# A change to a kernel

A Trainium2 kernel in raw Bass. Each change is traced through the code before it is run; then its result is given, and at the end why.

## The inputs

From the reference program:

~~~python
D_MODEL = 2048
BATCH = 1
SEQ = 256
DEPTH = 1
HEAD_DIM = 128
A_Q_HEADS = 8
A_KV_HEADS = 2
A_GROUP = A_Q_HEADS // A_KV_HEADS
A_HALF_WINDOW = 128
B_PATTERNS = ((128, 1), (512, 4), (2048, 16))
B_GROUPS = 3
B_HEADS_PER_GROUP = 4
B_HEADS = B_GROUPS * B_HEADS_PER_GROUP
B_HALF_SPAN = 64
N_BUCKETS = 32
MAX_DISTANCE = 1024
N_ATTN_HEADS = A_Q_HEADS + B_HEADS
PEER_HEADS = 8
PEER_NKEYS = 128
PEER_EXPERTS = PEER_NKEYS * PEER_NKEYS
PEER_QDIM = 256
PEER_TOPK = 16
PEER_TOKEN_BLOCK = 128
EPS = 1e-6
A_Q_W = A_Q_HEADS * HEAD_DIM
A_KV_W = A_KV_HEADS * HEAD_DIM
B_W = B_HEADS * HEAD_DIM
B_OUT_W = B_HEADS_PER_GROUP * HEAD_DIM
IN_WIDTH = A_Q_W + 2 * A_KV_W + 3 * B_W + 2 * D_MODEL
kernel_name = "hybrid_gated_swa_dilated_peer"
_drawn_inputs = setup_inputs
def setup_inputs(seed: int = 0) -> dict:
    key = jax.random.key(seed)
    ks = jax.random.split(key, 16)
    f32 = jnp.float32
    nrm = lambda k, shape, scale: jax.random.normal(k, shape, f32) * scale
    return {
        "x": nrm(ks[0], (BATCH, SEQ, D_MODEL), 1.0),
        "rel_bias": nrm(ks[1], (N_BUCKETS, N_ATTN_HEADS), 0.5),
        "norm_mix_g": 1.0 + nrm(ks[2], (DEPTH, D_MODEL), 0.01),
        "w_in": nrm(ks[3], (DEPTH, D_MODEL, IN_WIDTH), D_MODEL ** -0.5),
        "sink_a": nrm(ks[4], (DEPTH, A_Q_HEADS), 0.5),
        "w_oa": nrm(ks[5], (DEPTH, A_Q_W, D_MODEL), A_Q_W ** -0.5),
        "w_ob": nrm(ks[6], (DEPTH, B_OUT_W, D_MODEL), B_OUT_W ** -0.5),
        "w_out": nrm(ks[7], (DEPTH, D_MODEL, D_MODEL), D_MODEL ** -0.5),
        "norm_ffn_g": 1.0 + nrm(ks[8], (DEPTH, D_MODEL), 0.01),
        "peer_wq": nrm(ks[9], (DEPTH, D_MODEL, PEER_HEADS * PEER_QDIM), D_MODEL ** -0.5),
        "peer_keys": nrm(ks[10], (DEPTH, PEER_HEADS, 2, PEER_NKEYS, PEER_QDIM // 2), (PEER_QDIM // 2) ** -0.5),
        "peer_u": nrm(ks[11], (DEPTH, PEER_EXPERTS, D_MODEL), D_MODEL ** -0.5),
        "peer_v": nrm(ks[12], (DEPTH, PEER_EXPERTS, D_MODEL), PEER_HEADS ** -0.5),
        "norm_final_g": 1.0 + nrm(ks[13], (D_MODEL,), 0.01),
    }
def setup_inputs(seed=0):
    import zlib
    import numpy as np
    out = dict(_drawn_inputs(seed))
    spreads = {}
    factors = {'norm_mix_g': 6.396, 'sink_a': 8.0, 'norm_ffn_g': 22.984, 'norm_final_g': 30.776}
    for name, (base, spread) in spreads.items():
        noise = np.random.default_rng([zlib.crc32(name.encode()), seed]).standard_normal(out[name].shape)
        drawn = base * np.exp(spread * noise) if base else spread * noise
        out[name] = __import__('jax').numpy.asarray(drawn.astype(out[name].dtype))
    for name, factor in factors.items():
        out[name] = (out[name] * factor).astype(out[name].dtype)
    return out
~~~

## The kernel

This version passes the check below. Parts that the changes do not touch are left out, as marked.

~~~python
from contextlib import ExitStack
import numpy as np
import concourse.bass as bass
from concourse import mybir
F32 = mybir.dt.float32
F32R = mybir.dt.float32r
BF16 = mybir.dt.bfloat16
U32 = mybir.dt.uint32
ALU = mybir.AluOpType
ACT = mybir.ActivationFunctionType
AX = mybir.AxisListType
P = 128
T = 256
TT = T // P
D = 2048
KT = D // P
# ... lines 17 to 25 left out
PH, NK, TOPK = 8, 128, 16
# ... lines 27 to 31 left out
RAW, LOS = 4, 2
BODY = 4
N_QK, N_V, N_GATE = A_Q + B_H + A_KV + B_H, A_KV + B_H, 2 * KT
CHUNKS = {"qk": 2 * N_QK, "v": 2 * N_V, "gate": 2 * N_GATE, "o": KT + KT // 2,
          "out": 2 * KT, "pq": 2 * HC, "u": 2 * NK, "down": 2 * NK}
BLOCKS = {"qk": N_QK, "v": N_V, "gate": N_GATE, "o": KT, "out": KT, "pq": HC, "u": NK}
CHUNK0, BLOCK0 = {}, {}
_c = _b = 0
for _n in CHUNKS:
    CHUNK0[_n], BLOCK0[_n] = _c, _b
# ... lines 42 to 67 left out
    for g in range(B_G):
        kinds[1 + g, A_Q + g * B_S:A_Q + (g + 1) * B_S] = 1.0
    return kinds
UR = TT * PH + 1
U0 = UR + 2
# ... lines 73 to 78 stand in the diff
O_ORDER = [("a", 0), ("b", 0), ("a", 1)]
for _n in range(1, KT // 2):
    O_ORDER += [("b", _n), ("a", 2 * _n), ("a", 2 * _n + 1)]
O_DONE = [()] * len(O_ORDER)
for _c, (_kind, _n) in enumerate(O_ORDER):
# ... lines 84 to 89 left out
class Steps:
    def __init__(self, eng, sem):
        self.eng, self.sem, self.base, self.n, self.it, self.per, self.first = eng, sem, 0, 0, None, 0, 0
    def loop(self, it, per, first=0):
        self.it, self.per, self.first, self.n = it, per, first, 0
# ... lines 95 to 97 left out
        self.it, self.n = None, 0
    def did(self, ins):
        ins.then_inc(self.sem, 1)
        self.n += 1
        return ins
# ... lines 103 to 118 left out
    for it in range(1, peel):
# ... lines 120 to 140 left out
def build(nc, A, out):
    with ExitStack() as ctx:
        def sem(name):
            return ctx.enter_context(nc.semaphore(name))
        total = nc.sbuf_bytes_remaining // 32 * 32 - 32
        ctx.enter_context(nc.sbuf_tensor("slab", [P, total], mybir.dt.uint8))
# ... lines 147 to 152 left out
        def at(name, off, shape, dt=F32):
            return nc.alloc_sbuf_tensor_at(name, shape, dt, offset=off)
        raw = [at(f"raw{i}", RING + i * 4 * KB, [P, CW]) for i in range(RAW)]
        hi = [at(f"hi{i}", RING + (4 + i) * 4 * KB, [P, CW], F32R) for i in range(RAW)]
# ... lines 157 to 165 left out
        upper = [small(f"upper{i}", [P, T]) for i in range(2)]
        ident_at = misc[0]
        ident = small("ident", [P, P])
        ones = small("ones", [P, P])
        iota128 = small("iota128", [P, P])
# ... lines 171 to 174 left out
        stat = small("stat", [P, 8])
        group_max = small("group_max", [P, TT, B_G])
        one_at = misc[0]
        gate_t = small("gate_t", [P, T])
        rstd_in = nc.alloc_sbuf_tensor_at("rstd_in", [P, T], F32, offset=one_at)
# ... lines 180 to 185 stand in the diff
        v_nat = at("v_nat", ARENA + 34 * KB, [P, TT, N_V, HD])
        gates = at("gates", ARENA + 48 * KB, [P, 2 * KT, T])
        bias = at("bias", ARENA + 80 * KB, [P, HEADS, N_BIAS])
        prob = at("prob", ARENA + 110 * KB, [P, 2, B_G, T])
        prob_t = at("prob_t", ARENA + 116 * KB, [P, B_G, TT, T])
# ... lines 191 to 210 left out
        keys_sb = at("keys_sb", ARENA + 80 * KB, [P, HC, NK])
# ... lines 212 to 236 left out
        ps = [ctx.enter_context(nc.psum_tensor(f"ps{i}", [P, 512], F32)) for i in range(8)]
# ... lines 238 to 241 left out
        raw_landed = [sem(f"raw_landed{i}") for i in range(RAW)]
        hi_ready = sem("hi_ready")
        lo_ready = sem("lo_ready")
        chunk_used = sem("chunk_used")
        upper_ready = sem("upper_ready")
        block_summed = sem("block_summed")
# ... lines 248 to 269 left out
        x1_turned, x1_copied, x1_out = sem("x1_turned"), sem("x1_copied"), sem("x1_out")
        key_scores, score_ready, top_ready, top_kept = (
            sem("key_scores"), sem("score_ready"), sem("top_ready"), sem("top_kept"))
        best_ready, soft_ready, found_ready = sem("best_ready"), sem("soft_ready"), sem("found_ready")
# ... lines 274 to 282 stand in the diff
            sem("x2_in"), sem("g_final_in"), sem("x2_ready"), sem("x2_sq"), sem("y_ready"), sem("y_out"))
        block = ctx.enter_context(nc.Block())
        def flat(ap):
            return ap.rearrange("p a t -> p (a t)")
        def pick1(t, i):
            return flat(t[:, bass.ds(i, 1), :])
        @block.sync
        def _(sp):
            def load(name, it, s, first=False):
                c = CHUNK0[name] + BODY * it + s
                if not first:
                    sp.wait_ge(lo_ready, c - RAW + 1)
                src = A["w_" + name][bass.ds(BODY * it + s, 1), :, :].rearrange("a p n -> p (a n)")
                sp.dma_start(raw[s][:], src).then_inc(raw_landed[s], 16)
# ... lines 297 to 351 left out
            sp.dma_start(x1_dram.ap(), x1_nat[:].rearrange("p a d -> p (a d)")).then_inc(x1_out, 16)
# ... lines 353 to 357 left out
            sp.wait_ge(x1_out, 16)
# ... lines 359 to 374 left out
        def _(pool):
            pool.wait_ge(rescaled, 1)
            pool.wait_ge(block_summed, BLOCK0["v"] + 2)
            with pool.Fori(0, A_Q) as h:
                pool.wait_ge(scores_done, h + 1)
                nc.gpsimd.tensor_copy(q_now[:, 0, :], pick1(qk, h)).then_inc(q_staged, 1)
            with pool.Fori(0, B_S) as s:
                pool.wait_ge(scores_done, s + A_Q + 1)
                heads = qk[:, A_Q:A_Q + B_H, :].rearrange("p (g s) t -> p g s t", s=B_S)
                nc.gpsimd.tensor_copy(q_now[:], heads[:, :, bass.ds(s, 1), :].rearrange("p g a t -> p g (a t)")
# ... lines 385 to 387 left out
                for tt in range(TT):
                    vs = v_nat[:, tt, A_KV:, :].rearrange("p (g s) d -> p g s d", s=B_S)
                    nc.gpsimd.tensor_copy(v_now[:, tt, :, :], vs[:, :, bass.ds(s, 1), :].rearrange("p g a d -> p g (a d)")
                                          ).then_inc(v_staged, 1)
            pool.wait_ge(x1_ready, KT)
            nc.gpsimd.iota(iota16[:], [[1, TOPK]], base=0, channel_multiplier=0,
                           allow_small_or_imprecise_dtypes=True).then_inc(iota_ready, 1)
            pool.wait_ge(rstd_done, 1)
            for q in range(4):
                part = slice(4 * q, 4 * q + 4)
# ... lines 398 to 427 stand in the diff
                slot = s % RAW
                a.wait_ge(raw_landed[slot], it * 16 + (cb // 4 + s // 4) * 16 + 16)
                a.wait_ge(chunk_used, it * BODY + cb + s + 1)
                nc.scalar.copy(hi[slot][:], raw[slot][:]).then_inc(hi_ready, 1)
            def upper_of(b, e, used, multiplied_to=None):
                a.wait_ge(chunk_used, used + RAW)
                if multiplied_to is not None:
                    a.wait_ge(multiplied, multiplied_to)
                a.wait_ge(block_summed, b + 1)
                nc.scalar.copy(upper[e][:], ps[e][:, T:2 * T]).then_inc(upper_ready, 1)
            def body(name, it, after=None, used_by=None):
                c0, b0 = CHUNK0[name], BLOCK0[name]
                for s in range(BODY):
                    hi_of(c0, it, s + 2)
                    if name == "pq":
                        if s % 2:
                            n, e = it * 2 + s // 2, s // 2
                            a.wait_ge(chunk_used, it * BODY + c0 + s + 1 + RAW)
                            a.wait_ge(key_scores, n + 1)
                            nc.scalar.copy(query[e][:], ps[e][:, 0:T]).then_inc(block_summed, 1)
                    elif s % 2:
                        upper_of(it * 2 + b0 + s // 2, s // 2, it * BODY + c0 + s + 1,
                                 it * 2 + s // 2 - J_KEPT + 1 if used_by else None)
                    if after:
                        after(it, s)
            for ring in (vn_ready, score_ready, top_kept):
                a.sem_inc(ring, 2)
            a.sem_inc(o_ready, 1)
# ... lines 456 to 468 left out
            def line_and_root(it, s):
                if s == 1:
                    a.wait_ge(line_sum, 1)
                    nc.scalar.copy(line_sb[:], ps[6][0:HEADS, :]).then_inc(line_ready, 1)
# ... lines 473 to 479 left out
            def keep_v(it, s):
                if s % 2:
                    n, e = it * 2 + s // 2, s // 2 % 2
                    a.wait_ge(vt_turned, n + 3)
                    nc.scalar.copy(v_nat[:, :, bass.ds(n, 1), :].rearrange("p t a d -> p t (a d)"),
                                   ps[6 + e][:, 0:T].rearrange("p (t d) -> p t d", t=TT)).then_inc(vn_ready, 1)
            left = run(a, body, "v", (keep_v, 3), carry=True)
            def heads_a(h, s):
# ... lines 488 to 494 left out
                if s == 2:
                    a.wait_ge(prob_turned, h + 2)
                    nc.scalar.copy(prob_t[:, 0, :, :], ps[3][:].rearrange("p (k q) -> p k q", k=TT)).then_inc(prob_copied, 1)
                if s == 3:
                    a.wait_ge(pv_done, h + 1)
                    nc.scalar.copy(pick1(qk, h), ps[5][:, 0:T]).then_inc(o_ready, 1)
# ... lines 501 to 503 left out
            def slot(s4, last=False):
                def heads_b(half):
                    def f(it, s):
                        if last and half == 1 and s < 3:
# ... lines 508 to 510 left out
                            nc.scalar.copy(att[:, lo_:hi_, 0:T], qk[:, lo_:hi_, :]).then_inc(att_hi, 1)
# ... lines 512 to 521 left out
                        if half == 1 and s == 3:
                            a.wait_ge(pv_done, s4 + A_Q + 1)
                            nc.scalar.copy(pick1(qk, s4 + A_Q), ps[5][:, 0:T]).then_inc(o_ready, 1)
# ... lines 525 to 532 left out
            nc.scalar.copy(att[:, A_Q + B_S - 1, 0:T], qk[:, A_Q + B_S - 1, :]).then_inc(att_hi, 1)
            def sigmoid_of(n):
                a.wait_ge(block_summed, BLOCK0["gate"] + KT + n + 3)
                both = gates[:].rearrange("p (k n) t -> p k n t", k=2)[:, :, n, :]
                nc.scalar.activation(both, both, ACT.Sigmoid).then_inc(sig_ready, 1)
            def keep_merged(c):
                for n in O_DONE[c]:
                    a.wait_ge(merged_ready, n + 1)
                    nc.scalar.copy(move[:, n, 0:T], merged[n % 4][:]).then_inc(merged_hi, 1)
# ... lines 542 to 553 left out
            def keep_raw(it, s):
                if s % 2:
                    n = it * 2 + s // 2
                    a.wait_ge(x1_ready, n + 1)
                    nc.scalar.activation(move2[:, bass.ds(n, 1), 0:T].rearrange("p a t -> p (a t)"), pick1(x1, n), ACT.Copy,
                                         scale=g_ffn[:, bass.ds(n, 1)]).then_inc(raw_hi, 1)
            def square(it, s):
                if s % 2:
                    n = it * 2 + s // 2
                    a.wait_ge(sq_added, n + 1)
                    nc.scalar.activation(sq1[s // 2 % 2][:], pick1(x1, n), ACT.Square).then_inc(x1_sq, 1)
# ... lines 565 to 567 left out
            def root2(it, s):
# ... lines 569 to 573 left out
                if it == 2 and s == 2:
                    a.wait_ge(rstd_turned, 1)
                    nc.scalar.copy(rstd_tok[:], ps[5][:, 0:T].rearrange("p (t k) -> p t k", t=TT)[:, :, 0]).then_inc(rstd_kept, 1)
# ... lines 577 to 588 left out
            def keep_scores(it, s):
                if s % 2:
# ... lines 591 to 593 left out
                    nc.scalar.copy(score[e][:], ps[6 + e][:, 0:T].rearrange("p (t k) -> p t k", t=TT)).then_inc(score_ready, 1)
            def keep_top(it, s):
                if s % 2:
                    n, e = it * 2 + s // 2, s // 2 % 2
                    a.wait_ge(top_ready, n + 3)
                    nc.scalar.copy(top_s[:].rearrange("p t h c k -> p t (h c) k")[:, :, bass.ds(n, 1), :]
                                   .rearrange("p t a k -> p t (a k)"), top_now[e][:])
                    nc.scalar.copy(top_i[:].rearrange("p t h c k -> p t (h c) k")[:, :, bass.ds(n, 1), :]
                                   .rearrange("p t a k -> p t (a k)"), idx_now[e][:]).then_inc(top_kept, 1)
            left = run(a, body, "pq", (root2, 0), (keep_h2, 0), (turned, 3), (keep_scores, 3), (keep_top, 4),
                       carried=left, carry=True, peel=CHUNKS["pq"] // BODY)
            def gelu_of(j, e, dst):
                a.wait_ge(block_summed, j + BLOCK0["u"] + 3)
                nc.scalar.activation(dst, upper[e][:], ACT.Gelu).then_inc(act_ready, 1)
            def gelu_kept(it, s):
                if s == 0:
                    gelu_of(it * 2 - 1, 1, pick1(act, it * 2 - 1))
                if s == 2:
                    gelu_of(it * 2, 0, pick1(act, it * 2))
            a.wait_ge(x1_out, 16)
            body("u", 0, lambda it, s: (carried_out(left, s), gelu_kept(it, s) if s else None))
            with a.Fori(1, UR) as it:
                body("u", it, gelu_kept)
            a.wait_ge(best_ready, UR)
            for tt in range(TT):
                nc.scalar.activation(found_g[:, tt, :], found_g[:, tt, :], ACT.Exp, scale=rstd_tok[:, tt:tt + 1]
                                     ).then_inc(soft_ready, 1)
            def gelu_and_gates(it, s):
                gelu_kept(it, s)
# ... lines 623 to 628 stand in the diff
                if s == 0:
# ... lines 630 to 642 stand in the diff
                for s in range(BODY):
                    if not (last and s >= 2):
                        hi_of(c0, it, s + 2)
                    if s % 2 == 0 and not (last and s == 2):
                        act_hi_of(it * 2 + s // 2 + 1, (s // 2 + 1) % 2)
            with a.Fori(0, CHUNKS["down"] // BODY - 1) as it:
                down(it)
            down(CHUNKS["down"] // BODY - 1, last=True)
# ... lines 651 to 658 left out
        def _(v):
            me = Steps(v, dve_step)
            did, wait = me.did, me.wait
            def lo_of(cb, it, s):
                v.wait_ge(hi_ready, it * BODY + cb + s + 1)
                v.wait_ge(chunk_used, it * BODY + cb + s - LOS + 1 + RAW)
                nc.vector.tensor_tensor(lo[s % LOS][:], raw[s % RAW][:], hi[s % RAW][:].bitcast(F32), ALU.subtract
                                        ).then_inc(lo_ready, 1)
            def sum_of(name, n, bank, dst):
                v.wait_ge(upper_ready, n + (UPPER0[name] + 1))
                nc.vector.tensor_tensor(dst, ps[bank][:, 0:T], upper[bank][:], ALU.add).then_inc(block_summed, 1)
            def normed_sum_of(b, bank, dst):
                v.wait_ge(upper_ready, b + 1)
                nc.vector.tensor_tensor(upper[bank][:], ps[bank][:, 0:T], upper[bank][:], ALU.add).then_inc(halves_added, 1)
                v.wait_ge(halves_added, b + 1)
                nc.vector.tensor_tensor(dst, upper[bank][:], rstd_in[:], ALU.mult).then_inc(block_summed, 1)
# ... lines 675 to 677 left out
            def root_of(m, w, r, n):
                v.wait_ge(root_ready, n)
                for o, x0, x1_ in ((w, r, r), (w, w, m)):
                    did(nc.vector.tensor_tensor(o, x0, x1_, ALU.mult))
                    wait()
                did(nc.vector.tensor_scalar(w, w, -0.5, 1.5, ALU.mult, ALU.add))
                wait()
                did(nc.vector.tensor_tensor(r, r, w, ALU.mult))
                wait()
            def settle():
                v.sem_inc(settled, 1)
            def body(name, it, after=None):
                for s in range(BODY):
                    lo_of(CHUNK0[name], it, s + 1)
                    if after:
                        after(it, s)
# ... lines 694 to 700 stand in the diff
            def x_lo(k):
                v.wait_ge(x_hi, k + 1)
                ins = nc.vector.scalar_tensor_tensor(out=move[:, k, T:2 * T], in0=x_t[:, k, :], scalar=g_mix[:, k:k + 1],
                                                     in1=move[:, k, 0:T].bitcast(F32), op0=ALU.mult, op1=ALU.subtract)
                if k % 4 == 3:
                    ins.then_inc(move_ready, 1)
# ... lines 707 to 711 left out
            def rest_of_x(it, s):
                if not isinstance(it, int) or it:
# ... lines 714 to 727 left out
            def norm1():
# ... lines 729 to 732 left out
                v.wait_ge(block_summed, BARE + 2)
                nc.vector.tensor_tensor(qk[:, 0:BARE, :], qk[:, 0:BARE, :],
                                        rstd_in[:].unsqueeze(1).to_broadcast([P, BARE, T]), ALU.mult).then_inc(rescaled, 1)
                v.sem_inc(halves_added, BARE)
# ... lines 737 to 797 left out
            def slot(s4, last=False):
                def heads_b(half):
                    def f(it, s):
# ... lines 801 to 808 left out
                        if half == 0 and s == 2:
# ... lines 810 to 812 left out
                            if last:
                                v.sem_inc(bias_used, 1)
# ... lines 815 to 834 left out
            def weigh(c):
                kind, i = O_ORDER[c]
                v.wait_ge(chunk_used, CHUNK0["o"] + c + 1 + RAW)
# ... lines 838 to 842 left out
                else:
                    v.wait_ge(sig_ready, i + 1)
                    nc.vector.tensor_tensor(merged[i % 4][:], ps[i % 2][:, 0:T], gates[:, i, :], ALU.mult
                                            ).then_inc(block_summed, 1)
                for n in O_DONE[c]:
                    v.wait_ge(block_summed, BLOCK0["o"] + n + 3)
# ... lines 849 to 873 left out
            def keep_x1(it, s):
                if s % 2:
                    n = it * 2 + s // 2
                    sum_of("out", n, s // 2 % 2, pick1(x1, n))
                    v.wait_ge(block_summed, n + BLOCK0["out"] + 3)
                    nc.vector.tensor_tensor(pick1(x1, n), pick1(x1, n), pick1(x_again, n), ALU.add).then_inc(x1_ready, 1)
# ... lines 880 to 885 left out
            def split_raw(it, s):
                if s % 2:
                    n = it * 2 + s // 2
                    v.wait_ge(raw_hi, n + 1)
                    nc.vector.scalar_tensor_tensor(
# ... lines 891 to 893 left out
                        op0=ALU.mult, op1=ALU.subtract).then_inc(raw_ready, 1)
            left = run(v, body, "out", (keep_x1, 1), (split_raw, 2), (add_square, 2), carried=left, carry=True)
            def norm2(it, s):
# ... lines 897 to 901 left out
                if it == 1 and s == 1:
                    root_of(mean[:], work[:], rstd[:], 2)
                    v.sem_inc(rstd_done, 1)
# ... lines 905 to 983 left out
            v.sem_inc(best_ready, 1)
            body("u", 0, lambda it, s: (carried_out(left, s), keep_u(it, s) if s else None))
            me.flat()
            v.wait_ge(iota_ready, 1)
            v.wait_ge(top_kept, HC + 2)
            with v.Fori(1, UR) as it:
# ... lines 990 to 992 left out
            def divide(it, s):
                keep_u(it, s)
                if s == 1:
# ... lines 996 to 1001 left out
                    nc.vector.tensor_tensor(g, g, soft_sum[:].unsqueeze(2).to_broadcast([P, TT * PH, TOPK]), ALU.mult
                                            ).then_inc(found_ready, 1)
            def first_ones(it, s):
                keep_u(it, s)
                if s == 3:
                    v.wait_ge(found_turned, 3)
# ... lines 1008 to 1027 stand in the diff
                if s == 3:
                    multiplied_of(it * 2, 0)
            def spread_gates(it, s, last=False):
                g = it - U0
# ... lines 1032 to 1052 stand in the diff
                    multiply_u(it, s)
                body("u", it, keep_and_multiply)
            sum_of("u", NK - 1, 1, upper[1][:])
            multiplied_of(NK - 1, 1)
            def act_lo_of(j, r):
                v.wait_ge(act_hi_ready, j + 1)
                nc.vector.tensor_tensor(act_lo[r][:], pick1(act, j), act_hi[r][:].bitcast(F32), ALU.subtract
                                        ).then_inc(act_lo_ready, 1)
            act_lo_of(0, 0)
            def down(it, last=False):
                for s in range(BODY):
                    if not (last and s == 3):
                        lo_of(CHUNK0["down"], it, s + 1)
                    if s % 2 == 0 and not (last and s == 2):
                        act_lo_of(it * 2 + (s // 2 + 1), (s // 2 + 1) % 2)
            with v.Fori(0, CHUNKS["down"] // BODY - 1) as it:
                down(it)
            down(CHUNKS["down"] // BODY - 1, last=True)
            v.wait_ge(x2_in, 16)
            for tt in range(TT):
                v.wait_ge(down_done, tt + 1)
                for c in range(4):
                    x = x2[:, tt, c * 512:(c + 1) * 512]
                    nc.vector.tensor_tensor(x, ps[4 * tt + c][:], x, ALU.add).then_inc(x2_ready, 1)
            v.wait_ge(g_final_in, 16)
            for tt in range(TT):
# ... lines 1079 to 1083 left out
                for c in range(2):
                    half = slice(c * D // 2, (c + 1) * D // 2)
                    nc.vector.scalar_tensor_tensor(out=y[:, tt, half], in0=x2[:, tt, half], scalar=r, in1=g_final[:, half],
                                                   op0=ALU.mult, op1=ALU.mult).then_inc(y_ready, 1)
        @block.tensor
        def _(pe):
            def products(c, slot, lslot, items, last, there=None):
                def highs():
                    for n, (bank, col, m, begins, ends) in enumerate(items):
                        if there and not last:
                            there(n)
                        ins = nc.tensor.matmul(ps[bank][:], hi[slot][:, col:col + P], m, start=begins, stop=ends)
                    return ins
                def lows():
                    for n, (bank, col, m, begins, ends) in enumerate(items):
                        if there and last:
                            there(n)
                        ins = nc.tensor.matmul(ps[bank][:, 0:T], lo[lslot][:, col:col + P], m[:, 0:T], start=False,
                                               stop=False, skip_group_check=True)
                    return ins
                if last:
                    pe.wait_ge(lo_ready, c + 1)
                    lows()
                    ins = highs()
                else:
# ... lines 1109 to 1111 left out
                    ins = lows()
                ins.then_inc(chunk_used, 1)
            def added(c, slot, lslot, items, last, there=None):
                pe.wait_ge(lo_ready, c + 1)
                for n, (bank, col, m, first, last) in enumerate(items):
                    if there:
                        there(n)
                    for w, x, begins, ends in ((hi[slot], m[:, 0:T], first, False), (lo[lslot], m[:, 0:T], False, False),
                                               (hi[slot], m[:, T:2 * T], False, last)):
                        ins = nc.tensor.matmul(ps[bank][:, 0:T], w[:, col:col + P], x, start=begins, stop=ends)
                ins.then_inc(chunk_used, 1)
            def body(name, it, src=move, after=None, before=None, there=None, how=products):
                c0, b0 = CHUNK0[name], BLOCK0[name]
                for s in range(BODY):
                    b = it * 2 + (b0 + s // 2)
                    half = s % 2
                    items = [(s // 2, k * P, src[:, 8 * half + k, :], half == 0 and k == 0, half == 1 and k == 7)
                             for k in range(8)]
                    if before:
                        before(it, s)
                    if s % 2 == 0:
                        pe.wait_ge(block_summed, b + 1)
                    how(it * BODY + (c0 + s), s % RAW, s % LOS, items, s % 2 == 1, there(it, s) if there else None)
                    if after:
                        after(it, s)
            def after_body(name, it, after):
                body(name, it, after=after)
            pe.sem_inc(chunk_used, RAW)
            pe.sem_inc(vt_turned, 2)
# ... lines 1141 to 1147 stand in the diff
                        pe.wait_ge(move_ready, first + 2 * s + 2)
                return f
            def x_there(it, s):
                def f(n):
                    if s < 2 and n % 4 == 0:
                        pe.wait_ge(move_ready, 2 * s + n // 4 + 1)
                return f
            def line_and_squares(it, s):
                if s == 0:
                    pe.wait_ge(small_in, 16 * 3)
                    nc.tensor.matmul(ps[6][0:HEADS, :], table_sb[:], rows_sb[:], start=True, stop=True).then_inc(line_sum, 1)
                if s == 2:
                    pe.wait_ge(consts, 1)
                    pe.wait_ge(ssq_ready, 1)
                    for half in range(2):
                        ins = nc.tensor.matmul(ps[5][:, 0:T], ones[:], x_sq[:, half, :], start=half == 0, stop=half == 1)
                    ins.then_inc(ssq_sum, 1)
            body("qk", 0, there=x_there)
            body("qk", 1, after=line_and_squares)
            with pe.Fori(2, CHUNKS["qk"] // BODY) as it:
# ... lines 1168 to 1170 left out
            def turn_v(it, s):
                if s % 2:
                    n, e = it * 2 + s // 2, s // 2 % 2
                    pe.wait_ge(block_summed, n + (BLOCK0["v"] + 3))
                    pe.wait_ge(vn_ready, n + 1)
                    for tt in range(TT):
                        ins = nc.tensor.transpose(ps[6 + e][:, tt * P:(tt + 1) * P], v_t[e][:, tt * P:(tt + 1) * P], ident[:])
                    ins.then_inc(vt_turned, 1)
            left = run(pe, after_body, "v", (turn_v, 2), carry=True)
            def scores(n, q, k, banks):
                pe.wait_ge(q_staged, n + 1)
                for g in range(q):
                    for u in range(2):
                        ins = nc.tensor.matmul(ps[banks + g][:, u * T:(u + 1) * T], q_now[:, g, u * P:(u + 1) * P], k(g),
                                               start=True, stop=True)
                ins.then_inc(scores_done, 1)
            def turn_p(n, groups, bank):
                pe.wait_ge(prob_ready, n * 2 + 2)
                for g in range(groups):
                    for k in range(TT):
                        for u in range(2):
                            ins = nc.tensor.transpose(ps[bank + g][:, k * T + u * P:k * T + (u + 1) * P],
                                                      prob[:, u, g, k * P:(k + 1) * P], ident[:])
                ins.then_inc(prob_turned, 1)
            def times_v(n, copied, groups, val):
                pe.wait_ge(prob_copied, copied)
                pe.wait_ge(o_ready, n + 1)
                for g in range(groups):
                    for k in range(TT):
                        ins = nc.tensor.matmul(ps[5][:, 0:T], val(g, k), prob_t[:, g, k, :], start=g == 0 and k == 0,
                                               stop=g == groups - 1 and k == TT - 1)
                ins.then_inc(pv_done, 1)
# ... lines 1203 to 1226 left out
            for c, (kind, i) in enumerate(O_ORDER):
                if kind == "a":
                    pe.wait_ge(block_summed, BLOCK0["o"] + i + 1)
# ... lines 1230 to 1250 left out
            def squares_and_turns(it, s):
                if it == 0 and s == 3:
                    pe.wait_ge(sq_added, KT + 2)
                    nc.tensor.matmul(ps[5][:, 0:T], ones[:], ssq[:], start=True, stop=True).then_inc(ssq_sum, 1)
                if it == 2 and s == 0:
                    pe.wait_ge(rstd_done, 1)
                    for tt in range(TT):
                        ins = nc.tensor.transpose(ps[5][:, tt * P:(tt + 1) * P], rstd[:, tt * P:(tt + 1) * P], ident[:])
                    ins.then_inc(rstd_turned, 1)
                k = it * BODY + s - TURN0
                if s % 2 and 0 <= k < KT:
# ... lines 1262 to 1264 left out
                    for k in range(4):
                        ins = nc.tensor.transpose(ps[TURN_BANKS[n % TURNS]][:, k * P:(k + 1) * P],
                                                  x1[:, n % 4 * 4 + k, n // 4 * P:(n // 4 + 1) * P], ident[:])
                    ins.then_inc(x1_turned, 1)
            def score_keys(it, s):
                if s % 2:
                    n, e = it * 2 + s // 2, s // 2 % 2
                    pe.wait_ge(block_summed, n + (BLOCK0["pq"] + 3))
                    pe.wait_ge(score_ready, n + 1)
                    for tt in range(TT):
                        ins = nc.tensor.matmul(ps[6 + e][:, tt * NK:(tt + 1) * NK], query[e][:, tt * P:(tt + 1) * P],
                                               pick1(keys_sb, n), start=True, stop=True)
                    ins.then_inc(key_scores, 1)
# ... lines 1278 to 1280 left out
            def pq_body(name, it, after):
                body(name, it, src=move2, after=after, before=pq_there, there=raw_there, how=added)
            left = run(pe, pq_body, "pq", (squares_and_turns, 0), (score_keys, 2), carry=True, peel=CHUNKS["pq"] // BODY)
            pe.wait_ge(h2_ready, KT)
            body("u", 0, after=lambda it, s: carried_out(left, s))
            with pe.Fori(1, UR + 1) as it:
                body("u", it)
            pe.wait_ge(found_ready, 1)
            for n, t in enumerate((found_g[:], found_ij[:, 0, :, :], found_ij[:, 1, :, :])):
                for tt in range(TT):
                    ins = nc.tensor.transpose(ps[4 + n][:, tt * P:(tt + 1) * P], t[:, tt, :], ident[:])
                ins.then_inc(found_turned, 1)
            body("u", UR + 1)
# ... lines 1294 to 1312 stand in the diff
                nc.tensor.matmul(ps[b][:], zero[:, 0:P], zero[:], start=True, stop=False)
            def down(s, tt, last=False):
                r = s // 2
                for n, (a, w) in enumerate(((act_hi[r], hi[s]), (act_hi[r], lo[s % LOS]), (act_lo[r], hi[s]))):
                    for c in range(2):
                        stop = last and n == 2
                        ins = nc.tensor.matmul(ps[4 * tt + 2 * (s % 2) + c][:], a[:, tt * P:(tt + 1) * P],
                                               w[:, c * 512:(c + 1) * 512], start=False, stop=stop,
                                               skip_group_check=not stop)
                return ins
            def down_there(it, s):
                pe.wait_ge(lo_ready, it * BODY + (CHUNK0["down"] + s + 1))
                if s % 2 == 0:
                    pe.wait_ge(act_lo_ready, it * 2 + (s // 2 + 1))
            def down_body(it, steps):
                for s in steps:
                    down_there(it, s)
                    for tt in range(TT):
                        ins = down(s, tt)
                    ins.then_inc(chunk_used, 1)
            last = CHUNKS["down"] // BODY - 1
            with pe.Fori(0, last) as it:
# ... lines 1335 to 1393 left out
~~~

## The check

Each version is built for the chip and then run in the instruction-level simulator with its race detector on. The run must end, and the outputs must be finite and agree with the reference within bounds. A version can fail by a data race, a semaphore race, a deadlock, NaN or inf, wrong values, a read of memory that it has not written, or a refusal by the build. The simulator fills memory that was never written with NaN and refuses most reads of bytes that still belong to an earlier tile. The race detector takes semaphore waits and drains, with what follows from them, as order. Queue order serves between TensorE's matmuls and transposes, except in the row-tile case below; on another engine it does not order a compute instruction's write after an earlier compute instruction's read, whatever the distance. It also counts as data races, when nothing orders them, two engines on one PSUM bank and 32-partition quadrant, reads included; two matmuls from different row tiles of one tiling mode into one bank and quadrant; and two Pool instructions in which different Q7 cores both read or both write the same 16 partitions, the cores being counted from each operand's start partition. A wait on an engine's compute instruction covers its earlier compute instructions. Most reads of SBUF or PSUM bytes last written under another tensor's name are refused, padding included.

## Change 1, to the kernel above

~~~diff
--- before.py
+++ after.py
@@ -73,6 +73,12 @@
 J_KEPT = 2 * U0 - 1
 PAIRS = T // 2
 UG = U0 + PAIRS // BODY
+SPREAD_BANKS = (2, 3, 4, 7)
+SPREADS = len(SPREAD_BANKS)
+def pairs_before(j):
+    return min(max(0, 2 * (j - J_KEPT + 1)), PAIRS)
+def blocks_before(n):
+    return J_KEPT + n // 2
 TURN_BANKS = (2, 3, 4)
 TURNS = len(TURN_BANKS)
 TURN0 = 2 * BODY
@@ -180,6 +186,7 @@
         one_i = small("one_i", [P, 2, P])
         one_j = [small(f"one_j{i}", [P, 2, P]) for i in range(2)]
         zero = nc.alloc_sbuf_tensor_at("zero", [P, 512], BF16, offset=ident_at)
+        j_t = nc.alloc_sbuf_tensor_at("j_t", [P, T], F32, offset=ident_at)
         act_hi = [at(f"act_hi{i}", one_at + i * KB, [P, T], F32R) for i in range(2)]
         act_lo = [at(f"act_lo{i}", one_at + (2 + i) * KB, [P, T], F32R) for i in range(2)]
         qk = at("qk", ARENA, [P, N_QK, T])
@@ -274,9 +281,8 @@
         picked, picked_row = sem("picked"), sem("picked_row")
         iota_ready, found_turned, experts_ready = sem("iota_ready"), sem("found_turned"), sem("experts_ready")
         act_ready, move_free = sem("act_ready"), sem("move_free")
-        one_i_ready, one_j_ready, gates_spread, gated = (
-            sem("one_i_ready"), sem("one_j_ready"), sem("gates_spread"), sem("gated"))
-        one_j_gated, act_ones, multiplied = sem("one_j_gated"), sem("act_ones"), sem("multiplied")
+        one_i_ready, one_j_ready, gates_spread = sem("one_i_ready"), sem("one_j_ready"), sem("gates_spread")
+        gated, g_copied, multiplied = sem("gated"), sem("g_copied"), sem("multiplied")
         act_hi_ready, act_lo_ready = sem("act_hi_ready"), sem("act_lo_ready")
         zero_ready, down_done = sem("zero_ready"), sem("down_done")
         x2_in, g_final_in, x2_ready, x2_sq, y_ready, y_out = (
@@ -398,30 +404,26 @@
                 nc.gpsimd.tensor_tensor(xr[:, part, :], x1[:, part, :], rstd[:].unsqueeze(1).to_broadcast([P, 4, T]),
                                         ALU.mult).then_inc(xr_ready, 1)
             pool.wait_ge(xr_ready, 4)
-            pool.wait_ge(chunk_used, CHUNK0["u"] + RAW)
-            pool.wait_ge(x1_out, 16)
-            nc.gpsimd.memset(act[:, J_KEPT:80, :], 1.0).then_inc(act_ones, 1)
-            nc.gpsimd.memset(act[:, 116:NK, :], 1.0).then_inc(act_ones, 1)
             rows = top_i[:].rearrange("p t h c k -> p (t h) c k")
             pool.wait_ge(top_kept, HC + 2)
             with pool.Fori(0, TT * PH) as it:
                 pool.wait_ge(picked, it + 1)
                 r = rows[:, bass.ds(it, 1), :, :].rearrange("p a c k -> p (a c) k").unsqueeze(2).to_broadcast([P, 2, TOPK, TOPK])
                 nc.gpsimd.tensor_tensor(pick_b[:], pick[:], r, ALU.mult).then_inc(picked_row, 1)
-                nc.gpsimd.tensor_copy(pick1(act, it + 80).rearrange("p (a t) -> p a t", a=TT),
-                                      ones[:].unsqueeze(1).to_broadcast([P, TT, P])).then_inc(act_ones, 1)
             pool.wait_ge(found_turned, 3)
             nc.gpsimd.iota(iota128[:], [[1, P]], base=0, channel_multiplier=0,
                            allow_small_or_imprecise_dtypes=True).then_inc(iota_ready, 1)
-            nc.gpsimd.memset(act[:, 96:116, :], 1.0).then_inc(act_ones, 1)
-            pool.wait_ge(act_ones, TT * PH + 3)
+            pool.wait_ge(iota_ready, 2)
+            pool.wait_ge(experts_ready, 2)
+            for n in range(PAIRS):
+                if n >= 2:
+                    pool.wait_ge(gates_spread, n - 1)
+                for t in (2 * n, 2 * n + 1):
+                    ins = nc.gpsimd.tensor_scalar(one_j[n % 2][:, t % 2, :], iota128[:], j_t[:, t:t + 1], gate_t[:, t:t + 1],
+                                                  ALU.is_equal, ALU.mult)
+                ins.then_inc(one_j_ready, 1)
+            pool.wait_ge(gates_spread, PAIRS)
             nc.gpsimd.memset(zero[:], 0.0).then_inc(zero_ready, 1)
-            pool.wait_ge(experts_ready, 1)
-            with pool.Fori(0, PAIRS // BODY) as it:
-                for s in range(BODY):
-                    pool.wait_ge(one_j_ready, it * BODY + (s + 1))
-                    g = gate_t[:, bass.ds(it * 2 * BODY + 2 * s, 2)].unsqueeze(2).to_broadcast([P, 2, P])
-                    nc.gpsimd.tensor_tensor(one_j[s % 2][:], one_j[s % 2][:], g, ALU.mult).then_inc(one_j_gated, 1)
         @block.scalar
         def _(a):
             def hi_of(cb, it, s):
@@ -623,6 +625,7 @@
                 if s == 2:
                     a.wait_ge(found_turned, 3)
                     nc.scalar.copy(gate_t[:], ps[4][:, 0:T]).then_inc(experts_ready, 1)
+                    nc.scalar.copy(j_t[:], ps[6][:, 0:T]).then_inc(experts_ready, 1)
             body("u", UR, gelu_kept)
             body("u", UR + 1, gelu_and_gates)
             def gelu(it, s):
@@ -630,13 +633,32 @@
                     gelu_of(it * 2 - 1, 1, upper[1][:])
                 if s == 2:
                     gelu_of(it * 2, 0, upper[0][:])
-            with a.Fori(U0, CHUNKS["u"] // BODY) as it:
+            def gelu_split(j, e):
+                t = 2 * pairs_before(j)
+                a.wait_ge(block_summed, j + BLOCK0["u"] + 3)
+                if t < T:
+                    nc.scalar.activation(act[:, j, t:T], upper[e][:, t:T], ACT.Gelu)
+                nc.scalar.activation(upper[e][:, 0:t], upper[e][:, 0:t], ACT.Gelu).then_inc(act_ready, 1)
+            def keep_gates(it, s):
+                n = (it - U0) * BODY + s
+                j = blocks_before(n)
+                a.wait_ge(gates_spread, n + 1)
+                nc.scalar.copy(act[:, j:NK, 2 * n:2 * n + 2].rearrange("p j u -> p u j"),
+                               ps[SPREAD_BANKS[s]][:, 0:2 * P].rearrange("p (u j) -> p u j", u=2)[:, :, j:NK]
+                               ).then_inc(g_copied, 1)
+                if s == 0:
+                    gelu_split(it * 2 - 1, 1)
+                if s == 2:
+                    gelu_split(it * 2, 0)
+            for it in range(U0, UG):
+                body("u", it, keep_gates, used_by=multiplied)
+            with a.Fori(UG, CHUNKS["u"] // BODY) as it:
                 body("u", it, gelu, used_by=multiplied)
             gelu_of(NK - 1, 1, upper[1][:])
             def act_hi_of(j, r):
                 a.wait_ge(chunk_used, j * 2 + CHUNK0["down"] - 2 + RAW)
                 nc.scalar.copy(act_hi[r][:], pick1(act, j)).then_inc(act_hi_ready, 1)
-            a.wait_ge(gated, PAIRS + 2)
+            a.wait_ge(gated, PAIRS)
             act_hi_of(0, 0)
             def down(it, last=False):
                 c0 = CHUNK0["down"]
@@ -694,7 +716,6 @@
             v.sem_inc(block_summed, 2)
             v.sem_inc(top_ready, 2)
             v.sem_inc(sq_added, 2)
-            v.sem_inc(gated, 2)
             v.sem_inc(multiplied, 2)
             nc.vector.memset(ones[:], 1.0).then_inc(consts, 1)
             v.wait_ge(g_in, 16)
@@ -1008,20 +1029,29 @@
                     v.wait_ge(iota_ready, 2)
                     ones_of(0, 0)
             def ones_of(it, s):
-                e = s % 2
-                v.wait_ge(gates_spread, it * BODY + (s + 2))
-                for dst, src, ready in ((one_i, ps[5], one_i_ready), (one_j[e], ps[6], one_j_ready)):
-                    x = src[:, bass.ds(it * 2 * BODY + 2 * s, 2)].unsqueeze(2).to_broadcast([P, 2, P])
-                    nc.vector.tensor_tensor(dst[:], x, iota128[:].unsqueeze(1).to_broadcast([P, 2, P]), ALU.is_equal
-                                            ).then_inc(ready, 1)
+                n = it * BODY + s
+                if n:
+                    v.wait_ge(gates_spread, n)
+                x = ps[5][:, 2 * n:2 * n + 2].unsqueeze(2).to_broadcast([P, 2, P])
+                nc.vector.tensor_tensor(one_i[:], x, iota128[:].unsqueeze(1).to_broadcast([P, 2, P]), ALU.is_equal
+                                        ).then_inc(one_i_ready, 1)
             def gated_of(it, s):
-                v.wait_ge(gates_spread, it * BODY + (s + 3))
-                a2 = act[:, :, bass.ds(it * 2 * BODY + 2 * s, 2)].rearrange("p j u -> p u j")
-                nc.vector.tensor_tensor(a2, a2, ps[2 + s % 2][:, 0:2 * P].rearrange("p (u j) -> p u j", u=2), ALU.mult
-                                        ).then_inc(gated, 1)
-            def multiplied_of(j, e):
+                n = it * BODY + s
+                j = blocks_before(n)
+                v.wait_ge(gates_spread, n + 1)
+                v.wait_ge(act_ready, j)
+                a2 = act[:, 0:j, 2 * n:2 * n + 2].rearrange("p j u -> p u j")
+                nc.vector.tensor_tensor(a2, a2, ps[SPREAD_BANKS[s]][:, 0:2 * P].rearrange("p (u j) -> p u j", u=2)[:, :, 0:j],
+                                        ALU.mult).then_inc(gated, 1)
+            def multiplied_of(j, e, t=T):
                 v.wait_ge(act_ready, j + 1)
-                nc.vector.tensor_tensor(pick1(act, j), pick1(act, j), upper[e][:], ALU.mult).then_inc(multiplied, 1)
+                row = pick1(act, j)
+                nc.vector.tensor_tensor(row[:, 0:t], row[:, 0:t], upper[e][:, 0:t], ALU.mult).then_inc(multiplied, 1)
+            def multiply_split(it, s):
+                if s % 2:
+                    j, e = it * 2 - (s == 1), 1 if s == 1 else 0
+                    v.wait_ge(g_copied, pairs_before(j))
+                    multiplied_of(j, e, 2 * pairs_before(j))
             def multiply_u(it, s):
                 if s == 1:
                     multiplied_of(it * 2 - 1, 1)
@@ -1032,21 +1062,14 @@
                 if not (last and s == 3):
                     ones_of(g if s < 3 else g + 1, (s + 1) % BODY)
                 keep_u(it, s)
-                v.wait_ge(gated, g * BODY + (s + 2))
-                if s % 2 == 0:
-                    v.wait_ge(multiplied, g * 2 + (s // 2 + 2))
                 gated_of(g, s)
-                if s % 2:
-                    v.wait_ge(gated, g * BODY + (s + 3))
-                    multiply_u(it, s)
+                multiply_split(it, s)
             body("u", UR, divide)
             body("u", UR + 1, first_ones)
-            v.wait_ge(act_ones, TT * PH + 3)
-            v.wait_ge(act_ready, J_KEPT)
-            with v.Fori(U0, UG - 1) as it:
+            for it in range(U0, UG - 1):
                 body("u", it, spread_gates)
             body("u", UG - 1, lambda it, s: spread_gates(it, s, last=True))
-            v.wait_ge(gated, PAIRS + 2)
+            v.wait_ge(g_copied, PAIRS)
             with v.Fori(UG, CHUNKS["u"] // BODY) as it:
                 def keep_and_multiply(it, s):
                     keep_u(it, s)
@@ -1141,7 +1164,6 @@
             pe.sem_inc(scores_done, 1)
             pe.sem_inc(prob_turned, 1)
             pe.sem_inc(key_scores, 2)
-            pe.sem_inc(gates_spread, 2)
             def norm_there(first):
                 def f(it, s):
                     if s < 2:
@@ -1294,19 +1316,24 @@
             def spread_gates(it, s):
                 n = (it - U0) * BODY
                 pe.wait_ge(one_i_ready, n + (s + 1))
-                pe.wait_ge(one_j_gated, n + (s + 1))
-                pe.wait_ge(gated, n + (s + 1))
+                pe.wait_ge(one_j_ready, n + (s + 1))
+                if not (isinstance(it, int) and it == U0):
+                    pe.wait_ge(gated, n + (s + 1 - SPREADS))
+                    pe.wait_ge(g_copied, n + (s + 1 - SPREADS))
                 for u in range(2):
-                    ins = nc.tensor.matmul(ps[2 + s % 2][:, u * P:(u + 1) * P], one_i[:, u, :], one_j[s % 2][:, u, :],
+                    ins = nc.tensor.matmul(ps[SPREAD_BANKS[s]][:, u * P:(u + 1) * P], one_i[:, u, :], one_j[s % 2][:, u, :],
                                            start=True, stop=True)
                 ins.then_inc(gates_spread, 1)
-            with pe.Fori(U0, UG) as it:
+            pe.wait_ge(experts_ready, 2)
+            body("u", U0, before=spread_gates)
+            with pe.Fori(U0 + 1, UG) as it:
                 body("u", it, before=spread_gates)
             with pe.Fori(UG, CHUNKS["u"] // BODY) as it:
                 body("u", it)
             pe.drain().then_inc(move_free, 1)
             pe.wait_ge(zero_ready, 1)
-            pe.wait_ge(gated, PAIRS + 2)
+            pe.wait_ge(gated, PAIRS)
+            pe.wait_ge(g_copied, PAIRS)
             for b in (2, 3, 4, 5, 6, 7, 0, 1):
                 if b == 0:
                     pe.wait_ge(block_summed, BLOCK0["u"] + BLOCKS["u"] + 2)
~~~

### Trace

1. The diff, hunk by hunk.
 - Constants: `SPREAD_BANKS = (2, 3, 4, 7)`, `pairs_before`, `blocks_before`.
 - `j_t`, [P, 256] fp32 at `ident_at`, shares bytes with `ident`, `ones` and `zero`.
 - Semaphores: `one_j_gated` and `act_ones` go; `g_copied` comes.
 - Pool: the fills of `act` with ones go. Pool builds `one_j` from `iota128`, `j_t` and `gate_t`; the `zero` memset moves last.
 - ScalarE: a copy of `ps[6]` to `j_t`; `gelu_split`; `keep_gates`, which copies part of a spread bank to `act`; a loop over `U0..UG`; the final `gated` wait changes.
 - VectorE: the `gated` seed of 2 goes; `ones_of` writes `one_i` only; `gated_of` handles `act` rows 0 to j; `multiply_split` is new.
 - PE: the `gates_spread` seed of 2 goes; spreads go to four banks, with waits on `gated` and `g_copied` four pairs back; the first trip is peeled.

2. The numbers. `UR` = 2*8+1 = 17, `U0` = 19, `J_KEPT` = 37, `PAIRS` = 128, `UG` = 19+32 = 51, and "u" has 256/4 = 64 trips. Pair n runs in trip 19+n//4 at s = n%4. `blocks_before`: n=0 and 1 give 37, n=2 gives 38, n=64 gives 69, n=127 gives 100. `pairs_before`: j=36 gives 0, 37 gives 2, 38 gives 4, 100 gives 128. Row j has had its gates copied for exactly the pairs n with 37+n//2 <= j, which is n < 2*(j-36). The two functions agree.

3. Does `j_t` destroy `ident` or `ones` too early? `j_t` is 1 KiB, `ident` and `ones` 512 bytes each. ScalarE writes it after `a.wait_ge(found_turned, 3)`, the last printed transposes with `ident`. The printed uses of `ones` are squares matmuls long before, and PE completes its matmuls in order. The Pool fill that read `ones` is deleted. Pool reads `j_t` after `experts_ready` 2, and all 256 columns are written under that name. The `zero` memset waits `gates_spread` 128, which needs the last `one_j_ready`, so Pool's own reads are complete. Closed.

4. Is `one_j` safe? Pool waits `gates_spread >= n - 1` before pair n, so pair n-2 has been consumed from slot n%2. For n=2 that is 1, for n=127 it is 126. PE waits `one_j_ready >= n+1`, and the increment is on the second instruction of each pair, which covers the first. Both pointer scalars are fp32 [P,1], and all operands lie in SBUF, never PSUM. The `iota_ready` 2 wait orders the Pool read of `iota128` after its write. Closed.

5. Is `one_i` safe with one slot? `ones_of` for n waits `gates_spread >= n`, so PE has finished pair n-1. VectorE runs pair n+1's one-hot only after pair n's matmul. Closed.

6. Do banks 2, 3, 4 and 7 hold data still in use at the first spread? PE waits `experts_ready` 2 from ScalarE, covering its earlier PSUM copies (`score` from `ps[6 + e]`, `gate_t` from `ps[4]`), and `one_i_ready` 1 from VectorE. Closed for the printed readers.

7. Do ScalarE and VectorE write the same `act` bytes? Trip 19, s=0: ScalarE copies rows 37..127, columns 0:2, then `gelu_split(37, 1)` with t=4 writes row 37, columns 4:256, and turns `upper[1][:, 0:4]`. s=1 copies columns 2:4 from row 37; s=2 copies columns 4:6 from row 38. VectorE's `gated_of` for n=2 multiplies rows 0..37 in columns 4:6 after `act_ready` 38, which is row 37's gelu. `multiply_split` at s=1 takes row 37, columns 0:4, after `g_copied` 2. The last split, j=100, has t=256 and skips the `act` write. Regions and values agree.

8. Who reads a spread bank, and in what order? Both engines read the same one. ScalarE: `a.wait_ge(gates_spread, n + 1)`, then a copy from `ps[SPREAD_BANKS[s]]`, columns j:NK of each half. VectorE: `v.wait_ge(gates_spread, n + 1)`, `v.wait_ge(act_ready, j)`, then a multiply reading the same bank, columns 0:j. All 128 partitions are used by both. The Trainium skill's PSUM page says a ScalarE read with a VectorE read on one bank and quadrant collides, disjoint columns included. Does another wait order the pair?

9. Test at n=0, bank 2. VectorE needs `act_ready` 37. That is met by the gelu of block 36, in trip 18 at s=2, so the ScalarE copy of trip 19 is not covered. VectorE's earlier waits in this step: `lo_of(..., 1)` needs the hi half of chunk s=1, which ScalarE made at s=3 of trip 18 (`hi_of(c0, it, s + 2)`). `ones_of` for n=1 waits `gates_spread` 1, a PE increment. `keep_u` is partly left out, but a sum of block 37 would wait an `upper_ready` from trip 18's s=3. None follows ScalarE's copy of pair 0. `multiply_split` does wait `g_copied`, yet only at s=1, after `gated_of` for pairs 0 and 1.

10. The other direction at n=0: ScalarE's copy waits only `gates_spread` 1, behind its earlier work. PE's spread 0 needs `one_i_ready` 1, from trip 18 on VectorE, and does not cover `gated_of` 0. `gelu_split(37)`, which waits `block_summed`, comes after the copy and in any case tells nothing about the multiply. No order exists in either direction.

11. Is it only the first pair? n=2, bank 4: VectorE needs `act_ready` 38, from ScalarE's s=0, while the copy is at s=2. The middle pair n=64 needs `act_ready` 69, raised by block 68. That block is 2*35-2, gelu'd at s=2 of trip 34, and the copy of pair 64 is in trip 35. The last, n=127, needs `act_ready` 100, raised by block 99 at s=0 of trip 50, with the copy at s=3. The same pairing stays unordered throughout.

12. Reuse by PE: in trip 20 pair 4 goes to bank 2 after `gated` 1 and `g_copied` 1, so both reads of pair 0 are done. PE against readers is closed; only reader against reader is open.

13. Deadlock? At trip 19, s=1, VectorE waits `g_copied` 2; ScalarE's copy 1 needs spread 1, whose `one_i` was made at VectorE's s=0. At s=3 ScalarE's `upper_of` for block 39 wants `multiplied` 39-37+1 = 3, which is the seed 2 plus block 37's multiply at s=1. `g_copied` 4 follows. No cycle shows.

14. The tail: `act_hi` over `gate_t` waits `gated` 128, which implies all spreads and therefore all Pool reads of `gate_t`. PE waits both `gated` and `g_copied` at 128 before it zeroes the banks. Closed.

15. Weighing: the arithmetic, the aliases and the semaphore counts hold. The fault is the unordered pair of PSUM reads by ScalarE and VectorE on `ps[SPREAD_BANKS[s]]`, from pair 0 on. The check counts two engines on one bank and quadrant, reads included, and takes only waits and drains as order, so this should be reported on any schedule. The forecast is a data race, a PSUM bank conflict.

Verdict before the run: it fails with a data race (chance of passing: 5 in 100).

### Result

The version failed with a data race.

~~~text
PsumBankConflict: PSUM bank conflict (core 0): DVE READ(ps2) and the earlier Activation READ(ps2) both use PSUM bank 2, partitions 0-31, and nothing orders them: the earlier instruction is Activation instruction #761 and engine DVE is only synchronized with Activation instructions through #759.
Prior Instruction I-2472 : ACT TensorCopy wait:S[gates_spread]>=1 out=[dt.float32@act_138_set+9472:[[32768, 128], [1, 2], [256, 91]]] in=[dt.float32@ps2_set+37:[[512, 128], [128, 2], [1, 91]]]  update:S[g_copied]++1
Current Instruction I-5353 : DVE TensorTensor wait:S[act_ready]>=37 out=[dt.float32@act_138_set:[[32768, 128], [1, 2], [256, 37]]] in=[dt.float32@act_138_set:[[32768, 128], [1, 2], [256, 37]], dt.float32@ps2_set:[[512, 128], [128, 2], [1, 37]]] op=AluOpType.mult  update:S[gated]++1
~~~

## Trying a fix

Steps 8 and 9 found this: I-2472 is the copy of pair 0 in `keep_gates`, I-5353 is `gated_of` 0, both reading bank 2, and `act_ready` 37 reaches Activation only through #759, short of copy #761. The multiply needs `g_copied` at n + 1.

~~~diff
--- before.py
+++ after.py
@@ -1041,4 +1041,5 @@
                 v.wait_ge(gates_spread, n + 1)
                 v.wait_ge(act_ready, j)
+                v.wait_ge(g_copied, n + 1)
                 a2 = act[:, 0:j, 2 * n:2 * n + 2].rearrange("p j u -> p u j")
                 nc.vector.tensor_tensor(a2, a2, ps[SPREAD_BANKS[s]][:, 0:2 * P].rearrange("p (u j) -> p u j", u=2)[:, :, 0:j],
~~~

Every multiply now follows the copy of its own pair, and PE refills the bank only after `gated`, so both readers are ordered. The new risk is a cycle. Copies at s=1 and s=3 stand behind gelus whose sums `keep_u` likely makes before `gated_of` in the same step, and `multiplied` was raised a step earlier or more. Later copies are ordered after the counted ones, so no semaphore race is expected. A hidden second fault remains possible. Chance of passing: 85 in 100.

The patched version passed the check.

The pass confirms the added wait in `gated_of` and shows no cycle; the patched version was not run on a chip. The patch cures the fault. A pair's multiply can no longer run before or beside its copy; without an order between the two, the check allows neither. The forecast's reading of `keep_u` is a guess at left-out lines, marked as likely. The run that ended without deadlock fits it, but does not show those lines. The try also credits #759 to `act_ready` 37, which is wrong: the message gives #759 as the furthest point that DVE's waits reach together. The gelu of block 36, which raises `act_ready` 37, stands at least six instructions before #761, since the copies to `gate_t` and `j_t`, two copies of `hi_of` and one of `upper_of` lie between them. Another wait reached #759, likely that of the sum of block 37 in the left-out `keep_u`.

## Why change 1 failed

The deciding rule, two engines on one bank and quadrant with reads included, is stated by the check, and also by the Trainium skill's PSUM page. Before the change `gated_of` alone read the spread result, over all rows of `act`, of which rows 37 to 127 had been prefilled with ones.

That page reports overlapping ScalarE and VectorE reads raising `PSUM_COLLISION` with wrong data, so on a chip these two, where they overlap, would be expected to raise that error and mostly read wrong data (not run here).

The trace in hindsight. The right cause was reached. Step 8 found the two readers, step 9 decided it, and step 10 closed the other direction.

One slip in step 9: "yet only at s=1". The code tests `if s % 2`, so the `g_copied` wait stands at s=1 and s=3. Both come after `gated_of` 0, so the finding holds.

Step 3's sharing of `ones` and step 14's "`act_hi` over `gate_t`" rest on a left-out allocator; step 9 leaves part of `keep_u` unseen. The message settles that `keep_u` gave no order for pair 0. The later pairs of step 11 were not reported on their own: likely the same fault. The pass of the patched version agrees with step 13, which saw no cycle, though the patch adds a wait.

To carry over. When a change makes a second engine consume part of a PSUM result, look for an order between the two readers, by waits or drains, direct or through another engine: a shared wait on the producing matmul does not order them, and reads of disjoint columns of one bank and quadrant can still collide.
